# A change to a kernel

A Trainium2 kernel in Tile. Each change is traced through the code before it is run; then its result is given, and at the end why.

## The inputs

From the reference program:

~~~python
D_MODEL = 1024
BATCH = 1
SEQ = 256
DEPTH = 2
HEAD_DIM = 64
ROPE_THETA = 10000.0
Q_BLOCK = 128
LN_EPS = 1e-5
A_HEADS = 4
A_KV_RANK = 128
A_IDX_HEADS = 4
A_IDX_DIM = 64
A_TOPK_MAX = 256
B_HEADS = 4
B_BLOCK = 256
B_TOPK_BLOCKS = 3
C_HEADS = 8
C_KV_HEADS = 2
C_WINDOW = 128
N_BRANCH = 3
A_W = A_HEADS * HEAD_DIM
B_W = B_HEADS * HEAD_DIM
C_W = C_HEADS * HEAD_DIM
MIX_W = A_W + B_W + C_W
IN_SIZES = (A_W, A_KV_RANK, A_IDX_HEADS * A_IDX_DIM, A_IDX_DIM, A_IDX_HEADS,
            B_W, B_W, B_W,
            C_W, C_KV_HEADS * HEAD_DIM, C_KV_HEADS * HEAD_DIM,
            N_BRANCH * D_MODEL)
N_IN = sum(IN_SIZES)
N_EXPERTS = 16
N_GROUPS = 4
EXPERTS_PER_GROUP = N_EXPERTS // N_GROUPS
TOP_K = 2
D_EXPERT = 512
DN_ALPHA = (2 * DEPTH) ** 0.25
DN_BETA = (8 * DEPTH) ** -0.25
kernel_name = "hybrid_dsa_moba_swa_groupmoe_deepnorm"
_drawn_inputs = setup_inputs
def setup_inputs(seed: int = 0) -> dict:
    key = jax.random.key(seed)
    ks = jax.random.split(key, 20)
    nrm = lambda k, shape, scale: jax.random.normal(k, shape, jnp.float32) * scale
    w_branch = jnp.concatenate([
        nrm(ks[5], (DEPTH, A_W, D_MODEL), A_W ** -0.5),
        nrm(ks[6], (DEPTH, B_W, D_MODEL), B_W ** -0.5),
        nrm(ks[7], (DEPTH, C_W, D_MODEL), C_W ** -0.5)], axis=1)
    return {
        "x": nrm(ks[0], (BATCH, SEQ, D_MODEL), 1.0),
        "w_in": nrm(ks[1], (DEPTH, D_MODEL, N_IN), D_MODEL ** -0.5),
        "a_w_uk": nrm(ks[2], (DEPTH, A_KV_RANK, HEAD_DIM), A_KV_RANK ** -0.5),
        "a_w_uv": nrm(ks[3], (DEPTH, A_KV_RANK, HEAD_DIM), A_KV_RANK ** -0.5),
        "c_sinks": nrm(ks[4], (DEPTH, C_HEADS), 1.0),
        "w_branch": w_branch,
        "w_o": nrm(ks[8], (DEPTH, D_MODEL, D_MODEL), D_MODEL ** -0.5 * DN_BETA),
        "ln1_g": 1.0 + nrm(ks[9], (DEPTH, D_MODEL), 0.01),
        "ln1_b": nrm(ks[10], (DEPTH, D_MODEL), 0.01),
        "router_w": nrm(ks[11], (D_MODEL, N_EXPERTS), D_MODEL ** -0.5),
        "router_b": nrm(ks[12], (N_EXPERTS,), 0.01),
        "moe_w_gate": nrm(ks[13], (DEPTH, N_EXPERTS, D_MODEL, D_EXPERT), D_MODEL ** -0.5),
        "moe_w_up": nrm(ks[14], (DEPTH, N_EXPERTS, D_MODEL, D_EXPERT), D_MODEL ** -0.5),
        "moe_w_down": nrm(ks[15], (DEPTH, N_EXPERTS, D_EXPERT, D_MODEL), D_EXPERT ** -0.5 * DN_BETA),
        "ln2_g": 1.0 + nrm(ks[16], (DEPTH, D_MODEL), 0.01),
        "ln2_b": nrm(ks[17], (DEPTH, D_MODEL), 0.01),
    }
def setup_inputs(seed=0):
    import zlib
    import numpy as np
    out = dict(_drawn_inputs(seed))
    spreads = {}
    factors = {'c_sinks': 8.0, 'ln2_g': 2.929, 'ln2_b': 3.213}
    for name, (base, spread) in spreads.items():
        noise = np.random.default_rng([zlib.crc32(name.encode()), seed]).standard_normal(out[name].shape)
        drawn = base * np.exp(spread * noise) if base else spread * noise
        out[name] = __import__('jax').numpy.asarray(drawn.astype(out[name].dtype))
    for name, factor in factors.items():
        out[name] = (out[name] * factor).astype(out[name].dtype)
    return out
~~~

## The kernel

This version passes the check below. Parts that the changes do not touch are left out, as marked.

~~~python
# ... lines 1 to 5 stand in the diff
from concourse import mybir
from concourse._compat import with_exitstack
F32 = mybir.dt.float32
F32R = mybir.dt.float32r
I32 = mybir.dt.int32
AF = mybir.ActivationFunctionType
OP = mybir.AluOpType
AX = mybir.AxisListType
D = 1024
S = 256
T = 2
KD = D // 128
DEPTH = 2
HD = 64
NE = 16
DE = 512
CAP = 64
ALPHA = (2 * DEPTH) ** 0.25
EPS = 1e-5
NEG = -1.0e30
# ... lines 26 to 32 stand in the diff
          ("tri01", 128), ("upper", 128), ("cos", 128), ("sin", 128), ("iota", 64), ("rev4", 4),
          ("iota16", 16), ("nhalf", 1)]
CO = {}
_c = 0
# ... lines 37 to 40 left out
def make_consts():
# ... lines 42 to 60 left out
    put("iota", np.broadcast_to(np.arange(1, 65), (128, 64)))
    put("rev4", np.broadcast_to(4 - np.arange(4), (128, 4)))
    put("iota16", np.broadcast_to(np.arange(16), (128, 16)))
    put("nhalf", np.full((128, 1), -0.5))
    return c
# ... lines 66 to 72 stand in the diff
    big = ctx.enter_context(tc.tile_pool(name="big", bufs=nslots))
    wk = ctx.enter_context(tc.tile_pool(name="wk", bufs=nwork))
    sm = ctx.enter_context(tc.tile_pool(name="sm", bufs=2))
    pp = ctx.enter_context(tc.tile_pool(name="pp", bufs=1, space=bass.MemoryType.PSUM))
    ctx.enter_context(tc.manual_schedule())
    held = {"w": 0, "o": 0}
    target = {"o": 14}
    def slot(shape, dt, name, kind="o"):
        held[kind] += 1
        assert held["w"] + held["o"] <= nslots, (name, held)
        return big.tile(shape, dt, tag="s", name=name)
    def drop(n=1, kind="o"):
        held[kind] -= n
    def work(shape=(128, 512), dt=F32, name="wt"):
        return wk.tile(list(shape), dt, tag="w", name=name)
    def small(cols, name, dt=F32, p=128):
        return sm.tile([p, cols], dt, tag=name, name=name)
    def pmm(name="pm"):
        return pp.tile([128, 512], F32, tag="mm", name=name, bufs=4)
    def psc(name="ps"):
        return pp.tile([128, 512], F32, tag="sc", name=name, bufs=2)
    def ptp(name="pt"):
        return pp.tile([128, 512], F32, tag="tp", name=name, bufs=2)
# ... lines 96 to 121 left out
    def load_one():
        key, src, shape = loads[nxt[0]]
        nxt[0] += 1
        t = slot(shape, F32, "w_" + "_".join(map(str, key)), kind="w")
        nc.sync.dma_start(t, src)
        loaded[key] = t
    def pump():
        while nxt[0] < len(loads) and held["w"] < nslots - target["o"]:
            load_one()
    def get(key):
        while key not in loaded:
            load_one()
        return loaded.pop(key)
# ... lines 135 to 162 stand in the diff
    ident = cc("ident")
# ... lines 164 to 170 stand in the diff
            V.tensor_tensor(lo, src, hi.bitcast(F32), op=OP.subtract)
# ... lines 172 to 181 stand in the diff
        V.tensor_scalar(rs, mv[:, 1:2], EPS, None, op0=OP.add)
# ... lines 183 to 201 stand in the diff
        xh = slot([128, KD, S], F32R, "xh")
        xl = slot([128, KD, S], F32R, "xl")
        qk1 = slot([128, 8, S], F32, "qk1")
        qk2 = slot([128, 8, S], F32, "qk2")
        misc = slot([128, 2048], F32, "misc")
        oo = []
        th = []
        IQ, IK, QA, KA, CK = 0, 2, 3, 5, 6
# ... lines 210 to 212 left out
        am = misc[:, 1280:1664]
        iw = small(8, "iw").rearrange("p (t h) -> p t h", t=T)
        for j in range(4):
            p = ptp()
# ... lines 217 to 223 stand in the diff
        stages = [(c, q) for c in range(15) for q in range(4)]
        raw = {}
        staged = {}
        def stage(i):
# ... lines 228 to 238 left out
        def rope(dst, p, nh, t, dup=None):
            a, b = work(), work()
            n = nh * HD
            V.tensor_tensor(a[:, :n].rearrange("p (h d) -> p h d", h=nh), p.rearrange("p (h d) -> p h d", h=nh),
                            cosv[:, t, None, :].to_broadcast([128, nh, HD]), op=OP.mult)
            pv = p.rearrange("p (h s d) -> p h s d", h=nh, s=2)
            V.tensor_tensor(b[:, :n].rearrange("p (h s d) -> p h s d", h=nh, s=2), pv[:, :, ::-1, :],
                            sinv[:, t, None, :].rearrange("p o (s d) -> p o s d", s=2).to_broadcast([128, nh, 2, 32]),
                            op=OP.mult)
# ... lines 248 to 276 stand in the diff
            msk = cc("tri") if qb == 0 else cst[:, CO["zero"]:CO["zero"] + 256]
            for half in range(2):
                p = psc()
                r = slice(64 * half, 64 * half + 64)
                for j in range(2):
                    PE.matmul(p[:, nk * j:nk * j + nk], qk1[r, IQ + j, 128 * qb:128 * qb + 128],
                              qk1[r, IK, 0:nk], start=True, stop=True)
                r = work()
                A.activation(r[:, :2 * nk], p[:, :2 * nk], AF.Relu)
                for j in range(2):
# ... lines 287 to 293 stand in the diff
            amk = am[:, 0:128] if qb == 0 else am[:, 128:384]
            c01 = cc("tri01") if qb == 0 else cst[:, CO["one"]:CO["one"] + 256]
            for r in range(TOPK // 8):
# ... lines 297 to 321 stand in the diff
                PE.matmul(p[:, 128 * t:128 * t + 128], act[:, 128 * t:128 * t + 128],
                          uv[:, l].rearrange("p a d -> p (a d)"), start=True, stop=True)
# ... lines 324 to 365 stand in the diff
                for j, (q, k, msk, vc, snk, op_) in enumerate(heads):
                    PE.matmul(p[:, nk * j:nk * j + nk], q[rows_, 128 * qb:128 * qb + 128], k[rows_, 0:nk],
                              start=True, stop=True)
                sh = work(name="sc")
                mx = small(4, "mxu")
                for j, (q, k, msk, vc, snk, op_) in enumerate(heads):
                    V.tensor_tensor_reduce(sh[:, nk * j:nk * j + nk], p[:, nk * j:nk * j + nk], msk, 1.0,
                                           GONE if snk is None else sink8[:, l, snk + half:snk + half + 1],
                                           OP.add, OP.max, mx[:, j:j + 1])
# ... lines 375 to 398 stand in the diff
                for j in range(4):
                    PE.transpose(p2[:, 128 * j:128 * j + 128], s[half][:, 128 * j:128 * j + 128], ident)
# ... lines 401 to 407 stand in the diff
                for b in range(nb_):
                    for half in range(2):
                        c = vc[half]
                        PE.matmul(p3[64 * half:64 * half + 64, 128 * j:128 * j + 128], vt[:, b, c:c + 64],
                                  pts[half][:, nk * j + 128 * b:nk * j + 128 * b + 128],
                                  start=(b == 0), stop=(b == nb_ - 1))
            o0 = heads[0][5]
            if not oo:
                oo.extend(slot([128, KD, S], F32R, nm) for nm in ("oh", "ol"))
# ... lines 417 to 423 stand in the diff
        def heads_b(qb):
            m = cc("tri") if qb == 0 else cst[:, CO["zero"]:CO["zero"] + 256]
            return [(qk2[:, BQ + j], qk2[:, BK + j], m, (128 * j, 128 * j + 64), None, 2 + j) for j in range(2)]
        def heads_c(qb):
# ... lines 428 to 495 stand in the diff
            if i + LA < len(stages):
                stage(i + LA)
            nm, j = chunks[c]
            hl, n = staged.pop(i)
            if nm == "br":
                lh, ll = oo
            elif nm == "wo":
                lh, ll = mh, ml
            else:
                lh, ll = xh, xl
            first = q == 0 if nm != "br" else q < 3
            last = q == 3 if nm != "br" else q != 2
            if first:
                pa[c] = [pmm(), pmm()]
            for kk in range(2):
                k = 2 * q + kk
                for t in range(T):
                    ts = slice(128 * t, 128 * t + 128)
                    o = pa[c][t][:, :n]
                    PE.matmul(o, lh[:, k, ts], hl[:, 0, kk, :n], start=(first and kk == 0), stop=False)
# ... lines 516 to 521 stand in the diff
            ps = pa.pop(c)
            if nm == "in" and c < 5:
                pm[c] = ps
                done.add(c)
            elif nm == "in":
                g = c - 5
                if g % 2 == 0:
                    th.append(slot([128, 2, T, 512], F32, f"th{g // 2}"))
                for t in range(T):
                    A.activation(th[g // 2][:, g % 2, t], ps[t], AF.Tanh, scale=0.5)
            elif nm == "br":
                b = {0: 0, 1: 1, 3: 2}[q]
                g = 3 * j + b
                for t in range(T):
                    m = work(name="mg")
                    V.scalar_tensor_tensor(m, th[g // 2][:, g % 2, t], 1.0, ps[t], op0=OP.add, op1=OP.mult)
                    if b == 0:
                        mg[t] = m
                    else:
                        V.tensor_tensor(mg[t], mg[t], m, op=OP.add)
                if b == 2:
                    if j == 0:
# ... lines 544 to 578 stand in the diff
            for k in range(KD):
                PE.matmul(lg[:, NE * t:NE * t + NE], xT[t][k // 4][:, 128 * (k % 4):128 * (k % 4) + 128], rw[:, k],
                          start=(k == 0), stop=(k == KD - 1))
        xh = slot([128, T, KD, 128], F32R, "x1h")
        xl = slot([128, T, KD, 128], F32R, "x1l")
        sel = small(32, "sel")
# ... lines 585 to 591 stand in the diff
                        rb[:, None, :].to_broadcast([128, T, NE]), op=OP.add)
        s4 = sel.rearrange("p (g q) -> p g q", q=4)
        hi, lo = small(16, "hi"), small(16, "lo")
# ... lines 595 to 597 left out
        gs, g2, g3 = small(8, "gs"), small(8, "g2"), small(8, "g3")
# ... lines 599 to 601 left out
        V.tensor_tensor(g2, g2, g3, op=OP.max)
        V.tensor_tensor(gs, gs, g2, op=OP.add)
        gm = small(2, "gm")
        gs3, g23 = (z.rearrange("p (t g) -> p t g", t=T) for z in (gs, g2))
        V.tensor_reduce(gm, gs3, axis=AX.X, op=OP.max)
        V.tensor_tensor(g23, gs3, gm[:, :, None].to_broadcast([128, T, 4]), op=OP.is_equal)
        V.tensor_tensor(g23, g23, cc("rev4")[:, None, :].to_broadcast([128, T, 4]), op=OP.mult)
        V.tensor_reduce(gm, g23, axis=AX.X, op=OP.max)
# ... lines 610 to 619 left out
        V.tensor_scalar(msk, msk, GONE, None, op0=OP.is_equal)
# ... lines 621 to 628 left out
        comb = small(32, "comb")
        ssum = small(2, "ssum")
        V.tensor_tensor(comb, aff, msk, op=OP.mult)
        c3 = comb.rearrange("p (t e) -> p t e", t=T)
        V.tensor_reduce(ssum, c3, axis=AX.X, op=OP.add)
        V.reciprocal(ssum, ssum)
        V.tensor_tensor(c3, c3, ssum[:, :, None].to_broadcast([128, T, NE]), op=OP.mult)
        pos = small(32, "pos")
        V.scalar_tensor_tensor(pos, pc[:, 0:32], 1.0, msk, op0=OP.add, op1=OP.mult)
        fl = small(1, "fl", p=1)
# ... lines 639 to 654 stand in the diff
            for j in range(4):
                p = ptp()
                for kk in range(2):
# ... lines 658 to 682 stand in the diff
            y = ys.pop(p)
            for t in range(T):
                for h in range(2):
# ... lines 686 to 693 stand in the diff
                ws = [get((l, nm, 2 * p + a, hf)) for a in range(2)]
                for kk in range(4):
                    for a in range(2):
# ... lines 697 to 702 stand in the diff
            with tc.If(flag > 0):
                cov = small(32, "cov")
                ec, ce, o1, o2 = small(1, "ec"), small(2, "ce"), small(16, "o1"), small(16, "o2")
                xs, ht = [work(), work()], [work(), work()]
                ws = [work() for _ in range(4)]
                pg, pu = [pmm(), pmm()], [pmm(), pmm()]
                pt, po = [ptp(), ptp()], [psc(), psc()]
                V.scalar_tensor_tensor(cov, pos, float(cap), comb, op0=OP.is_gt, op1=OP.mult)
                V.memset(ec, 0.0)
                with tc.For_i(0, NE, 1) as e:
# ... lines 713 to 730 left out
                    for t in range(T):
# ... lines 732 to 736 left out
                        for k in range(4):
                            PE.transpose(pt[t][:, 128 * k:128 * k + 128], b[:, 128 * k:128 * k + 128], ident)
                        A.activation(ht[t], pt[t], AF.Copy, scale=0.5)
                    for n in range(2):
                        for k in range(4):
                            w = ws[k]
                            nc.sync.dma_start(w, moe_w_down[l].rearrange("e (p k) f -> e p k f", k=4)
                                              [bass.ds(e, 1), :, k, 512 * n:512 * n + 512]
                                              .rearrange("o p f -> p (o f)"))
# ... lines 746 to 752 stand in the diff
            up_("g", p, pg)
            a = work(name="tg")
            A.activation(a, pg, AF.Tanh, scale=0.5)
            V.scalar_tensor_tensor(a, a, 1.0, pg, op0=OP.add, op1=OP.mult)
            up_("u", p, pu)
            he = work(name="he")
# ... lines 759 to 775 stand in the diff
            pT = ptp()
            for k in range(4):
                PE.transpose(pT[:, 128 * k:128 * k + 128], he[:, 128 * k:128 * k + 128], ident)
            ht = work(name="ht")
            A.copy(ht, pT)
            pd = [pmm(), pmm()]
            for hf in range(2):
                ws = [get((l, "d", 2 * p + a, hf)) for a in range(2)]
                for kk in range(2):
                    k = 2 * hf + kk
                    for n in range(2):
                        for a in range(2):
                            PE.matmul(pd[n][64 * a:64 * a + 64], ht[:, 128 * k + 64 * a:128 * k + 64 * a + 64],
                                      ws[a][:, kk, 512 * n:512 * n + 512], start=(k == 0), stop=(k == 3))
                if p == 7:
                    target["o"] = 14
                put(2)
# ... lines 793 to 820 stand in the diff
        a = np.ascontiguousarray(inputs[name])
        arrays[f"in_{name}_dram"] = a
        args.append(nc.dram_tensor(f"in_{name}_dram", a.shape, mybir.dt.from_np(a.dtype), kind="ExternalInput").ap())
    for i, (shape, dtype) in enumerate(_OUTS):
        args.append(nc.dram_tensor(f"out_{i}_dram", shape, mybir.dt.from_np(np.dtype(dtype)),
# ... lines 826 to 830 left out
~~~

## The check

Each version is built for the chip and then run in the instruction-level simulator with its race detector on. The run must end, and the outputs must be finite and agree with the reference within bounds. A version can fail by a data race, a semaphore race, a deadlock, NaN or inf, wrong values, a read of memory that it has not written, or a refusal by the build. The simulator fills memory that was never written with NaN and refuses most reads of bytes that still belong to an earlier tile. Tile gives a tile its slot at its first write; tiles of one tag take their slots in the order in which the code first writes them, while other ready work may be reordered; a deadlock over slots is found when the kernel is built. The race detector takes semaphore waits and drains, with what follows from them, as order. Queue order serves between TensorE's matmuls and transposes, except in the row-tile case below; on another engine it does not order a compute instruction's write after an earlier compute instruction's read, whatever the distance. It also counts as data races, when nothing orders them, two engines on one PSUM bank and 32-partition quadrant, reads included; two matmuls from different row tiles of one tiling mode into one bank and quadrant; and two Pool instructions in which different Q7 cores both read or both write the same 16 partitions, the cores being counted from each operand's start partition. A wait on an engine's compute instruction covers its earlier compute instructions. Most reads of SBUF or PSUM bytes last written under another tensor's name are refused, padding included.

## Change 1, to the kernel above

~~~diff
--- before.py
+++ after.py
@@ -1,5 +1,6 @@
 import math
 from contextlib import ExitStack
+from functools import partial
 import numpy as np
 import concourse.bass as bass
 import concourse.tile as tile
@@ -26,7 +27,7 @@
 GONE = -3.0e38
 FAR = 3.0e38
 TOPK = 64
-NIN = 5316
+RATE = 0.8
 QKV_CHUNKS = [(384, 708), (0, 384), (708, 1220), (1220, 1732), (1732, 2244)]
 GATE0 = 2244
 CONSTS = [("ident", 128), ("zero", 128), ("tri", 128), ("prev", 128), ("tri2", 128), ("one", 128),
@@ -66,7 +67,7 @@
 @with_exitstack
 def kernel_body(ctx: ExitStack, tc: tile.TileContext, x, w_in, a_w_uk, a_w_uv, c_sinks, w_branch,
                       w_o, ln1_g, ln1_b, router_w, router_b, moe_w_gate, moe_w_up, moe_w_down,
-                      ln2_g, ln2_b, consts, out, depth=DEPTH, cap=CAP, nslots=21, nwork=12):
+                      ln2_g, ln2_b, consts, out, depth=DEPTH, cap=CAP, nslots=23, nwork=12):
     nc = tc.nc
     V, A, G, PE = nc.vector, nc.scalar, nc.gpsimd, nc.tensor
     cpool = ctx.enter_context(tc.tile_pool(name="cpool", bufs=1))
@@ -135,28 +136,31 @@
     def put(n=1):
         drop(n, "w")
         pump()
-    xt = slot([128, T, D], F32, "xt")
+    xt = [slot([128, T, D], F32, "xt")]
     xr = x[0].rearrange("(t p) d -> p t d", p=128)
     cst = cpool.tile([128, NCONST], F32, name="cst")
+    nc.scalar.dma_start(cst[:, :128], consts[:, :128])
     for t in range(T):
-        nc.sync.dma_start(xt[:, t], xr[:, t])
-    nc.scalar.dma_start(cst, consts)
-    pump()
-    rows = cpool.tile([8, D], F32, name="rows")
-    for l in range(DEPTH):
-        for j, r in enumerate((ln1_g, ln1_b, ln2_g, ln2_b)):
-            nc.scalar.dma_start(rows[4 * l + j:4 * l + j + 1, :], r[l:l + 1, :])
+        nc.sync.dma_start(xt[0][:, t], xr[:, t])
+    load_one()
+    load_one()
+    nc.sync.dma_start(cst[:, 128:], consts[:, 128:])
+    load_one()
+    load_one()
+    rows = cpool.tile([64, 128], F32, name="rows")
+    for j, r in enumerate((ln1_g, ln1_b, ln2_g, ln2_b)):
+        nc.sync.dma_start(rows[16 * j:16 * j + 16, :], r.rearrange("l (c d) -> (l c) d", c=8))
     sinks = cpool.tile([128, DEPTH, 8], F32, name="sinks")
-    nc.scalar.dma_start(sinks, bass.AP(tensor=c_sinks.tensor, offset=c_sinks.offset,
+    nc.sync.dma_start(sinks, bass.AP(tensor=c_sinks.tensor, offset=c_sinks.offset,
                                        ap=[[0, 128], [1, DEPTH * 8]]))
     rb = cpool.tile([128, NE], F32, name="rb")
-    nc.scalar.dma_start(rb, bass.AP(tensor=router_b.tensor, offset=router_b.offset, ap=[[0, 128], [1, NE]]))
+    nc.sync.dma_start(rb, bass.AP(tensor=router_b.tensor, offset=router_b.offset, ap=[[0, 128], [1, NE]]))
     rw = cpool.tile([128, KD, NE], F32, name="rw")
-    nc.scalar.dma_start(rw, router_w.rearrange("(k p) e -> p k e", p=128))
+    nc.sync.dma_start(rw, router_w.rearrange("(k p) e -> p k e", p=128))
     uv = cpool.tile([128, DEPTH, 2, HD], F32, name="uv")
     for l in range(DEPTH):
-        nc.scalar.dma_start(uv[:, l, 0, :], a_w_uk[l])
-        nc.scalar.dma_start(uv[:, l, 1, :], a_w_uv[l])
+        nc.sync.dma_start(uv[:, l, 0, :], a_w_uk[l])
+        nc.sync.dma_start(uv[:, l, 1, :], a_w_uv[l])
     def cc(name, n=None, p=128):
         w = dict(CONSTS)[name] if n is None else n
         return cst[:p, CO[name]:CO[name] + w]
@@ -164,7 +168,8 @@
     cosv = cc("cos").rearrange("p (t d) -> p t d", t=T)
     sinv = cc("sin").rearrange("p (t d) -> p t d", t=T)
     sink8 = cpool.tile([128, DEPTH, 8], F32, name="sink8")
-    V.tensor_scalar(sink8, sinks, 8.0, None, op0=OP.mult)
+    G.tensor_scalar(sink8, sinks, 8.0, None, op0=OP.mult)
+    pump()
     def split(hi, lo, src, scale=None):
         if scale is None:
             A.copy(hi, src)
@@ -172,10 +177,9 @@
         else:
             A.activation(hi, src, AF.Copy, scale=scale)
             V.scalar_tensor_tensor(lo, src, scale, hi.bitcast(F32), op0=OP.mult, op1=OP.subtract)
-    def layer_norm(t, r0):
-        st = small(12, "bn")
-        for h in range(2):
-            V.bn_stats(st[:, 6 * h:6 * h + 6], xt[:, t, 512 * h:512 * h + 512])
+    def ln_stats(st, t, h):
+        V.bn_stats(st[:, 6 * h:6 * h + 6], xt[0][:, t, 512 * h:512 * h + 512])
+    def ln_scale(st):
         mv = small(2, "mv")
         V.bn_aggr(mv, st)
         rs = small(1, "rs")
@@ -183,19 +187,20 @@
         rstd = small(1, "rstd")
         G.tensor_tensor(rstd, rs, cc("nhalf"), op=OP.pow)
         return mv, rstd
-    def ln_rows(r, mk):
+    def ln_rows(j, l, mk):
         res = []
         for h in range(2):
             p = mk()
-            PE.matmul(p, ident[0:8, r:r + 1].to_broadcast([8, 128]), rows[:, 512 * h:512 * h + 512],
-                      start=True, stop=True)
+            for c in range(4):
+                r = 16 * j + 8 * l + 4 * h + c
+                PE.matmul(p[:, 128 * c:128 * c + 128], ident[0:64, r:r + 1].to_broadcast([64, 128]), rows,
+                          start=True, stop=True)
             res.append(p)
         return res
-    def ln_apply(t, mv, rstd, gp, bp):
-        for h in range(2):
-            s = xt[:, t, 512 * h:512 * h + 512]
-            V.scalar_tensor_tensor(s, s, mv[:, 0:1], gp[h], op0=OP.subtract, op1=OP.mult)
-            V.scalar_tensor_tensor(s, s, rstd, bp[h], op0=OP.mult, op1=OP.add)
+    def ln_apply(t, h, mv, rstd, gp, bp):
+        s = xt[0][:, t, 512 * h:512 * h + 512]
+        V.scalar_tensor_tensor(s, s, mv[:, 0:1], gp[h], op0=OP.subtract, op1=OP.mult)
+        V.scalar_tensor_tensor(s, s, rstd, bp[h], op0=OP.mult, op1=OP.add)
     def mixer(l):
         target["o"] = 14
         pump()
@@ -217,7 +222,7 @@
             for kk in range(2):
                 for t in range(T):
                     PE.transpose(p[:, 256 * kk + 128 * t:256 * kk + 128 * t + 128],
-                                 xt[:, t, 128 * (2 * j + kk):128 * (2 * j + kk) + 128], ident)
+                                 xt[0][:, t, 128 * (2 * j + kk):128 * (2 * j + kk) + 128], ident)
             split(xh[:, 2 * j:2 * j + 2].rearrange("p k t -> p (k t)"),
                   xl[:, 2 * j:2 * j + 2].rearrange("p k t -> p (k t)"), p)
         chunks = [("in", i) for i in range(11)] + [("br", 0), ("br", 1), ("wo", 0), ("wo", 1)]
@@ -248,29 +253,30 @@
             av, bv = (z[:, :n].rearrange("p (h d) -> p h d", h=nh) for z in (a, b))
             if dup:
                 av, bv = (z[:, :, None, :].to_broadcast([128, nh, dup, HD]) for z in (av, bv))
-                V.tensor_tensor(dst.rearrange("p (h u d) -> p h u d", h=nh, u=dup), av, bv, op=OP.add)
+                G.tensor_tensor(dst.rearrange("p (h u d) -> p h u d", h=nh, u=dup), av, bv, op=OP.add)
             else:
-                V.tensor_tensor(dst.rearrange("p (h d) -> p h d", h=nh), av, bv, op=OP.add)
+                G.tensor_tensor(dst.rearrange("p (h d) -> p h d", h=nh), av, bv, op=OP.add)
         def to_heads(dst, toks, n):
-            for j in range(0, n, 2):
-                m = min(2, n - j)
-                p = ptp()
-                for i in range(m):
-                    for t in range(T):
-                        PE.transpose(p[:, 256 * i + 128 * t:256 * i + 128 * t + 128],
-                                     toks[t][:, 128 * (j + i):128 * (j + i) + 128], ident)
-                A.copy(dst[:, j:j + m].rearrange("p k t -> p (k t)"), p[:, :256 * m])
+            p = ptp()
+            for i in range(n):
+                for t in range(T):
+                    PE.transpose(p[:, 256 * i + 128 * t:256 * i + 128 * t + 128],
+                                 toks[t][:, 128 * i:128 * i + 128], ident)
+            A.copy(dst.rearrange("p k t -> p (k t)"), p[:, :256 * n])
         pm = {}
         def prep0():
             tk = [work(), work()]
             for t in range(T):
                 p = pm[0][t]
                 rope(tk[t][:, 0:256], p[:, 0:256], 4, t)
+                V.tensor_copy(iw[:, t], p[:, 320:324])
+                yield .7, 1
                 rope(tk[t][:, 256:384], p[:, 256:320], 1, t, dup=2)
-                V.tensor_copy(iw[:, t], p[:, 320:324])
-                yield
-            to_heads(qk1[:, IQ:IQ + 3], tk, 3)
-            yield
+                yield .4, 1
+            yield 0, 1
+            to_heads(qk1[:, IQ:IQ + 2], tk, 2)
+            to_heads(qk1[:, IK:IK + 1], [z[:, 256:384] for z in tk], 1)
+            yield 0, 2
         def index(qb):
             nk = 128 * (qb + 1)
             acc = sco[:, 0:128] if qb == 0 else sco[:, 128:384]
@@ -287,7 +293,7 @@
                     h = 2 * j + half
                     V.scalar_tensor_tensor(acc, r[:, nk * j:nk * j + nk], iw[:, qb, h:h + 1],
                                            msk if h == 0 else acc, op0=OP.mult, op1=OP.add)
-                yield
+                yield .4 * (qb + 1), 1
         def topk(qb):
             nk = 128 * (qb + 1)
             acc = sco[:, 0:128] if qb == 0 else sco[:, 128:384]
@@ -297,25 +303,25 @@
                 mx = small(8, "mx")
                 V.max(mx, acc)
                 V.match_replace(acc, mx, acc, GONE)
-                yield
+                yield .4 + .35 * qb, 1
             V.scalar_tensor_tensor(amk, acc, GONE, c01, op0=OP.is_equal, op1=OP.mult)
             V.tensor_scalar(amk, amk, -NEG, NEG, op0=OP.mult, op1=OP.add)
-            yield
+            yield .4, 2
         def prep1():
             tk = [work(), work()]
             for t in range(T):
                 p = pm[1][t]
+                A.copy(tk[t][:, 256:384], p[:, 256:384])
                 rope(tk[t][:, 0:256], p[:, 0:256], 4, t)
-                V.tensor_copy(tk[t][:, 256:384], p[:, 256:384])
-                yield
-            to_heads(qk1[:, QA:QA + 2], tk, 2)
-            yield
+                yield .7, 1
             act = work()
             p = ptp()
             for t in range(T):
                 PE.transpose(p[:, 128 * t:128 * t + 128], tk[t][:, 256:384], ident)
             A.copy(act[:, :256], p[:, :256])
-            yield
+            yield 0, 1
+            to_heads(qk1[:, QA:QA + 2], tk, 2)
+            yield 0, 1
             p = ptp()
             ka = work()
             for t in range(T):
@@ -324,42 +330,47 @@
             for t in range(T):
                 rope(ka[:, 128 * t:128 * t + 128], p[:, 128 * t:128 * t + 64], 1, t, dup=2)
                 A.copy(vt[:, t, 384:448], p[:, 128 * t + 64:128 * t + 128])
-            yield
+            yield .8, 3
             to_heads(qk1[:, KA:KA + 1], [ka[:, 0:128], ka[:, 128:256]], 1)
-            yield
+            yield 0, 1
         def prep2():
             tk = [work(), work()]
-            for t in range(T):
-                rope(tk[t], pm[2][t], 8, t)
-                yield
+            for j in range(2):
+                for t in range(T):
+                    rope(tk[t][:, 256 * j:256 * j + 256], pm[2][t][:, 256 * j:256 * j + 256], 4, t)
+                    yield .7, 1
+            yield 0, 1
             to_heads(qk2[:, BQ:BQ + 2], tk, 2)
-            yield
+            yield 0, 1
             to_heads(qk2[:, BK:BK + 2], [z[:, 256:512] for z in tk], 2)
-            yield
+            yield 0, 1
         def prep3():
             tk = [work(), work()]
             for t in range(T):
                 A.copy(vt[:, t, 0:256], pm[3][t][:, 0:256])
                 rope(tk[t][:, 0:256], pm[3][t][:, 256:512], 4, t)
-                yield
+                yield .7, 1
+            yield 0, 1
             to_heads(qk2[:, CQ:CQ + 2], tk, 2)
-            yield
+            yield 0, 1
         def prep4():
             tk = [work(), work()]
             for t in range(T):
                 p = pm[4][t]
-                rope(tk[t][:, 0:256], p[:, 0:256], 4, t)
                 rope(tk[t][:, 256:512], p[:, 256:384], 2, t, dup=2)
                 A.copy(vt[:, t, 256:384], p[:, 384:512])
-                yield
+                yield .4, 1
+                rope(tk[t][:, 0:256], p[:, 0:256], 4, t)
+                yield .7, 1
+            to_heads(qk1[:, CK:CK + 2], [z[:, 256:512] for z in tk], 2)
+            yield 0, 1
             to_heads(qk2[:, CQ + 2:CQ + 4], tk, 2)
-            yield
-            to_heads(qk1[:, CK:CK + 2], [z[:, 256:512] for z in tk], 2)
-            yield
+            yield 0, 2
         def unit(qb, heads):
             nk = 128 * (qb + 1)
             n = len(heads)
-            s, rc = [], []
+            s, su, es = [], [], [None, None]
+            h0 = heads[0][4]
             for half in range(2):
                 p = psc()
                 rows_ = slice(64 * half, 64 * half + 64)
@@ -375,24 +386,24 @@
                 nb = small(4, "nb")
                 V.tensor_scalar(nb[:, :n], mx[:, :n], -0.125, None, op0=OP.mult)
                 s.append(sh)
-                su = small(4, "su")
+                su.append(small(4, f"su{half}"))
                 for j in range(n):
                     A.activation(sh[:, nk * j:nk * j + nk], sh[:, nk * j:nk * j + nk], AF.Exp, bias=nb[:, j:j + 1],
-                                 scale=0.125, accum_out=su[:, j:j + 1])
-                h0 = heads[0][4]
+                                 scale=0.125, accum_out=su[half][:, j:j + 1])
                 if h0 is not None:
-                    es = small(4, "es")
-                    V.tensor_tensor(es[:, :n], sinks.rearrange("p l (j s) -> p l j s", s=2)[:, l, h0 // 2:h0 // 2 + n, half],
+                    es[half] = small(4, f"es{half}")
+                    V.tensor_tensor(es[half][:, :n],
+                                    sinks.rearrange("p l (j s) -> p l j s", s=2)[:, l, h0 // 2:h0 // 2 + n, half],
                                     nb[:, :n], op=OP.add)
-                    A.activation(es[:, :n], es[:, :n], AF.Exp)
-                yield
+                    A.activation(es[half][:, :n], es[half][:, :n], AF.Exp)
+                yield .8, 1 + half
+            for half in range(2):
                 if h0 is not None:
-                    V.tensor_tensor(su[:, :n], su[:, :n], es[:, :n], op=OP.add)
-                V.reciprocal(su[:, :n], su[:, :n])
-                for j in range(n):
-                    V.tensor_scalar(sh[:, nk * j:nk * j + nk], sh[:, nk * j:nk * j + nk], su[:, j:j + 1], None,
-                                    op0=OP.mult)
-            yield
+                    V.tensor_tensor(su[half][:, :n], su[half][:, :n], es[half][:, :n], op=OP.add)
+                V.reciprocal(su[half][:, :n], su[half][:, :n])
+                sv = s[half][:, :nk * n].rearrange("p (j k) -> p j k", j=n)
+                G.tensor_tensor(sv, sv, su[half][:, :n, None].to_broadcast([128, n, nk]), op=OP.mult)
+                yield .2, 1 + half
             pts = []
             for half in range(2):
                 p2 = ptp()
@@ -401,7 +412,7 @@
                 pt = work(name="pT")
                 A.copy(pt, p2)
                 pts.append(pt)
-            yield
+                yield 0, 1 + half
             p3 = ptp()
             nb_ = nk // 128
             for j, (q, k, msk, vc, snk, op_) in enumerate(heads):
@@ -417,7 +428,7 @@
             oh, ol = oo
             split(oh[:, o0:o0 + n, 128 * qb:128 * qb + 128], ol[:, o0:o0 + n, 128 * qb:128 * qb + 128],
                   p3[:, :128 * n].rearrange("p (j t) -> p j t", j=n))
-            yield
+            yield .5, 1
         def heads_a(qb):
             m = am[:, 0:128] if qb == 0 else am[:, 128:384]
             return [(qk1[:, QA + j], qk1[:, KA], m, (384, 384), None, j) for j in range(2)]
@@ -428,68 +439,68 @@
             m = cc("tri") if qb == 0 else cst[:, CO["prev"]:CO["prev"] + 256]
             return [(qk2[:, CQ + j], qk1[:, CK + j // 2], m, (256 + 64 * (j // 2),) * 2, 2 * j, 4 + j)
                     for j in range(4)]
-        def units():
-            return [unit(1, heads_b(1)), unit(0, heads_c(0)), unit(1, heads_c(1)[:2]), unit(1, heads_c(1)[2:]),
-                    unit(0, heads_a(0) + heads_b(0)), unit(1, heads_a(1))]
-        def seq(*gens):
-            for g in gens:
-                yield from g
-        def pipe(gens, depth=3):
-            live = []
-            gens = list(gens)
-            while gens or live:
-                if gens and len(live) < depth:
-                    live.insert(0, gens.pop(0))
-                for g in reversed(list(live)):
-                    try:
-                        next(g)
-                    except StopIteration:
-                        live.remove(g)
-                    yield
         done = set()
-        def main_tasks():
-            yield 0, prep0()
-            yield 0, seq(index(0), index(1), mark("index"))
-            for c, f in ((1, prep1), (2, prep2), (3, prep3), (4, prep4)):
-                yield c, f()
-            u = units()
-            yield 4, pipe(u[:4], 2)
-            yield "topk", pipe(u[4:], 2)
-        def side_tasks():
-            yield "index", topk(0)
-            yield "index", seq(topk(1), mark("topk"))
         def mark(what):
             done.add(what)
             return
             yield
+        def seq(*gens):
+            for g in gens:
+                yield from g
         class Track:
             def __init__(self, tasks):
-                self.tasks = list(tasks)
-            def step(self):
-                while self.tasks:
+                self.tasks, self.at = list(tasks), 0
+            def step(self, now):
+                while self.tasks and self.at <= now:
                     need, g = self.tasks[0]
                     if need not in done:
-                        return False
+                        return None
                     try:
-                        next(g)
-                        return True
+                        cost, gap = next(g)
+                        self.at = now + gap
+                        return cost
                     except StopIteration:
                         self.tasks.pop(0)
-                return False
-        tracks = [Track(main_tasks()), Track(side_tasks())]
-        def fill():
-            return any([t.step() for t in tracks])
+                return None
+        us = [("p3", unit(1, heads_b(1))), ("p4", unit(0, heads_c(0))), ("p4", unit(1, heads_c(1)[:2])),
+              ("p4", unit(1, heads_c(1)[2:])), ("topk", unit(0, heads_a(0) + heads_b(0))),
+              ("topk", unit(1, heads_a(1)))]
+        tracks = [Track([(0, prep0()), (0, seq(index(0), index(1), mark("index"))), (1, prep1()), (2, prep2()),
+                         (3, seq(prep3(), mark("p3"))), (4, seq(prep4(), mark("p4")))]),
+                  Track(us[0::2]), Track(us[1::2]),
+                  Track([("index", topk(0)), ("index", seq(topk(1), mark("topk")))])]
+        clock = [0, 0.0]
+        def fill(rate=RATE):
+            clock[0] += 1
+            clock[1] = min(clock[1] + rate, 1.0)
+            for t in tracks:
+                if clock[1] > 0:
+                    c = t.step(clock[0])
+                    clock[1] -= c or 0
         LA = 2
+        late = [0]
+        later = {}
         for i in range(LA):
             stage(i)
         pa = {}
         mg = {}
+        st, gb = [], []
+        def merged(mg, j, h2, mh, ml):
+            p = ptp()
+            for kk in range(2):
+                for t in range(T):
+                    PE.transpose(p[:, 256 * kk + 128 * t:256 * kk + 128 * t + 128],
+                                 mg[t][:, 128 * (2 * h2 + kk):128 * (2 * h2 + kk) + 128], ident)
+            k0 = 4 * j + 2 * h2
+            split(mh[:, k0:k0 + 2].rearrange("p k t -> p (k t)"),
+                  ml[:, k0:k0 + 2].rearrange("p k t -> p (k t)"), p, scale=0.5)
         mh = ml = None
         for i, (c, q) in enumerate(stages):
             if c == 11 and q == 0:
-                while fill():
-                    pass
-                assert not any(t.tasks for t in tracks)
+                while any(t.tasks for t in tracks):
+                    fill(9.0)
+                    late[0] += 1
+                print("late steps", late)
                 drop(2 + 2 + 1)
                 target["o"] = 11
                 pump()
@@ -516,6 +527,8 @@
                     PE.matmul(o, ll[:, k, ts], hl[:, 0, kk, :n], start=False, stop=False)
                     PE.matmul(o, lh[:, k, ts], hl[:, 1, kk, :n], start=False, stop=(last and kk == 1))
                 fill()
+                for f in later.pop((i, kk), ()):
+                    f()
             drop()
             if not last:
                 continue
@@ -544,35 +557,37 @@
                         mh = slot([128, KD, S], F32R, "mh")
                         ml = slot([128, KD, S], F32R, "ml")
                     for h2 in range(2):
-                        p = ptp()
-                        for kk in range(2):
-                            for t in range(T):
-                                PE.transpose(p[:, 256 * kk + 128 * t:256 * kk + 128 * t + 128],
-                                             mg[t][:, 128 * (2 * h2 + kk):128 * (2 * h2 + kk) + 128], ident)
-                        k0 = 4 * j + 2 * h2
-                        split(mh[:, k0:k0 + 2].rearrange("p k t -> p (k t)"),
-                              ml[:, k0:k0 + 2].rearrange("p k t -> p (k t)"), p, scale=0.5)
+                        later.setdefault((i + 2, h2), []).append(partial(merged, mg, j, h2, mh, ml))
+                    mg = {}
                     if j == 1:
                         drop(2 + 3)
                         target["o"] = 6
                         pump()
             else:
                 for t in range(T):
-                    s = xt[:, t, 512 * j:512 * j + 512]
+                    s = xt[0][:, t, 512 * j:512 * j + 512]
                     V.scalar_tensor_tensor(s, s, ALPHA, ps[t], op0=OP.mult, op1=OP.add)
+                    if j == 0:
+                        st.append(small(12, f"bn{t}"))
+                    ln_stats(st[t], t, j)
+                if j == 0:
+                    later[(i + 1, 1)] = [lambda: gb.append(ln_rows(0, l, psc))]
+                    later[(i + 2, 1)] = [lambda: gb.append(ln_rows(1, l, ptp))]
         drop(2)
-        st = [layer_norm(t, 4 * l) for t in range(T)]
-        gp, bp = ln_rows(4 * l, psc), ln_rows(4 * l + 1, ptp)
+        sc = [ln_scale(st[t]) for t in range(T)]
         for t in range(T):
-            ln_apply(t, *st[t], gp, bp)
+            for h in range(2):
+                ln_apply(t, h, *sc[t], *gb)
     def moe(l):
+        target["o"] = 3
+        pump()
         xT = [[work() for _ in range(2)] for _ in range(T)]
         lg = pmm()
         for t in range(T):
             for j in range(2):
                 p = ptp()
                 for kk in range(4):
-                    PE.transpose(p[:, 128 * kk:128 * kk + 128], xt[:, t, 128 * (4 * j + kk):128 * (4 * j + kk) + 128],
+                    PE.transpose(p[:, 128 * kk:128 * kk + 128], xt[0][:, t, 128 * (4 * j + kk):128 * (4 * j + kk) + 128],
                                  ident)
                 (A.copy if j else V.tensor_copy)(xT[t][j], p)
         for t in range(T):
@@ -585,7 +600,7 @@
         aff = small(32, "aff")
         A.activation(aff, lg[:, :32], AF.Exp, scale=-1.0)
         for t in range(T):
-            A.copy(xh[:, t].rearrange("p k q -> p q k"), xt[:, t].rearrange("p (q k) -> p q k", k=KD))
+            A.copy(xh[:, t].rearrange("p k q -> p q k"), xt[0][:, t].rearrange("p (q k) -> p q k", k=KD))
         V.tensor_scalar(aff, aff, 1.0, None, op0=OP.add)
         V.reciprocal(aff, aff)
         V.tensor_tensor(sel.rearrange("p (t e) -> p t e", t=T), aff.rearrange("p (t e) -> p t e", t=T),
@@ -639,16 +654,18 @@
         V.tensor_reduce(fl, pc[0:1, 32:48], axis=AX.X, op=OP.max)
         fi = small(1, "fi", dt=I32, p=1)
         V.tensor_scalar(fi, fl, float(cap), None, op0=OP.is_gt)
-        Sx = slot([128, T, NE, 64], F32R, "Sx")
+        for t in range(T):
+            V.tensor_tensor(xl[:, t].rearrange("p k q -> p q k"), xt[0][:, t].rearrange("p (q k) -> p q k", k=KD),
+                            xh[:, t].rearrange("p k q -> p q k").bitcast(F32), op=OP.subtract)
+        drop()
+        xt[0] = None
+        Sx = {}
         def onehot(q):
-            V.tensor_tensor(Sx[:, :, 4 * q:4 * q + 4].rearrange("p t e s -> p t e s"),
-                            cc("iota")[:, None, None, :].to_broadcast([128, T, 4, 64]),
+            Sx[q] = work((128, T, 4, 64), F32R, name="Sx")
+            V.tensor_tensor(Sx[q], cc("iota")[:, None, None, :].to_broadcast([128, T, 4, 64]),
                             pos.rearrange("p (t e) -> p t e", t=T)[:, :, 4 * q:4 * q + 4, None].to_broadcast([128, T, 4, 64]),
                             op=OP.is_equal)
         onehot(0)
-        for t in range(T):
-            V.tensor_tensor(xl[:, t].rearrange("p k q -> p q k"), xt[:, t].rearrange("p (q k) -> p q k", k=KD),
-                            xh[:, t].rearrange("p k q -> p q k").bitcast(F32), op=OP.subtract)
         xe = {}
         def gather(q):
             xe[q] = slot([128, KD, 256], F32, "xe")
@@ -658,25 +675,28 @@
                     k = 2 * j + kk
                     o = p[:, 256 * kk:256 * kk + 256]
                     for t in range(T):
-                        r = Sx[:, t, 4 * q:4 * q + 4].rearrange("p e s -> p (e s)")
+                        r = Sx[q][:, t].rearrange("p e s -> p (e s)")
                         PE.matmul(o, xh[:, t, k], r, start=(t == 0), stop=False)
                         PE.matmul(o, xl[:, t, k], r, start=False, stop=(t == T - 1))
                 A.copy(xe[q][:, 2 * j:2 * j + 2].rearrange("p k s -> p (k s)"), p)
         gather(0)
-        for q in range(1, 4):
-            onehot(q)
-        for t in range(T):
-            V.tensor_scalar(xt[:, t], xt[:, t], ALPHA, None, op0=OP.mult)
-        pcs = ptp()
-        for p in range(NE // 2):
-            for t in range(T):
-                PE.matmul(pcs[:, 16 * p:16 * p + 16],
-                          Sx[:, t, 2 * p:2 * p + 2].rearrange("p e s -> p (e s)").bitcast(F32),
-                          comb[:, NE * t:NE * t + NE], start=(t == 0), stop=(t == T - 1))
-        cs = small(8, "cs")
-        V.tensor_scalar(cs[0:64], pcs[0:64, 0:128:18], 0.5, None, op0=OP.mult)
-        V.tensor_scalar(cs[64:128], pcs[64:128, 1:128:18], 0.5, None, op0=OP.mult)
-        ys = {}
+        def slot_weights(p):
+            pcs = ptp()
+            for a in range(2):
+                for t in range(T):
+                    PE.matmul(pcs[64 * a:64 * a + 64, 0:1], Sx[p // 2][:, t, 2 * (p % 2) + a].bitcast(F32),
+                              comb[:, NE * t + 2 * p + a:NE * t + 2 * p + a + 1], start=(t == 0), stop=(t == T - 1))
+            cs = small(1, "cs")
+            V.tensor_scalar(cs, pcs[:, 0:1], 0.5, None, op0=OP.mult)
+            return cs
+        def accumulator():
+            xt[0] = slot([128, T, D], F32, "acc")
+            for t in range(T):
+                a = xt[0][:, t].rearrange("p (q k) -> p q k", k=KD)
+                h, lo_ = (z[:, t].rearrange("p k q -> p q k").bitcast(F32) for z in (xh, xl))
+                V.tensor_tensor(a, h, lo_, op=OP.add)
+                V.tensor_scalar(xt[0][:, t], xt[0][:, t], ALPHA, None, op0=OP.mult)
+        ys, st2 = {}, []
         sts = {}
         def scatter(p):
             st = sts.pop(p)
@@ -686,8 +706,12 @@
                     o = psc()
                     PE.matmul(o, st[:, 128 * t:128 * t + 128], y[h][0], start=True, stop=False)
                     PE.matmul(o, st[:, 128 * t:128 * t + 128], y[h][1], start=False, stop=True)
-                    s = xt[:, t, 512 * h:512 * h + 512]
+                    s = xt[0][:, t, 512 * h:512 * h + 512]
                     V.tensor_tensor(s, s, o, op=OP.add)
+                    if p == 7:
+                        if h == 0:
+                            st2.append(small(12, f"bn{t}"))
+                        ln_stats(st2[t], t, h)
         def up_(nm, p, o):
             q = p // 2
             for hf in range(2):
@@ -697,6 +721,8 @@
                         c0 = 64 * (2 * (p % 2) + a)
                         PE.matmul(o[64 * a:64 * a + 64], xe[q][:, 4 * hf + kk, c0:c0 + 64], ws[a][:, kk],
                                   start=(hf == 0 and kk == 0), stop=(hf == 1 and kk == 3))
+                if p == 0:
+                    target["o"] = 4
                 put(2)
         def over():
             flag = nc.values_load(fi[0:1, 0:1], min_val=0, max_val=1)
@@ -746,7 +772,7 @@
                             for t in range(T):
                                 PE.matmul(po[t], ht[t][:, 128 * k:128 * k + 128], w, start=(k == 0), stop=(k == 3))
                         for t in range(T):
-                            s = xt[:, t, 512 * n:512 * n + 512]
+                            s = xt[0][:, t, 512 * n:512 * n + 512]
                             V.scalar_tensor_tensor(s, po[t], ce[:, t:t + 1], s, op0=OP.mult, op1=OP.add)
         for p in range(NE // 2):
             pg, pu = pmm(), pmm()
@@ -759,17 +785,22 @@
             V.tensor_tensor(he.rearrange("p (k q) -> p q k", k=4), a.rearrange("p (q k) -> p q k", k=4),
                             pu.rearrange("p (q k) -> p q k", k=4), op=OP.mult)
             if p == 0:
+                target["o"] = 4
+                accumulator()
                 over()
             if p % 2 == 1:
                 drop()
                 if p < 7:
+                    onehot((p + 1) // 2)
                     gather((p + 1) // 2)
             if p > 0:
                 scatter(p - 1)
             pS = ptp()
             for t in range(T):
                 PE.transpose(pS[:, 128 * t:128 * t + 128],
-                             Sx[:, t, 2 * p:2 * p + 2].rearrange("p e s -> p (e s)").bitcast(F32), ident)
+                             Sx[p // 2][:, t, 2 * (p % 2):2 * (p % 2) + 2].rearrange("p e s -> p (e s)").bitcast(F32),
+                             ident)
+            cs = slot_weights(p)
             st = work(dt=F32R, name="st")
             A.copy(st[:, :256], pS[:, :256])
             sts[p] = st
@@ -793,28 +824,30 @@
             y = []
             for n in range(2):
                 yh, yl = work(dt=F32R, name="yh"), work(dt=F32R, name="yl")
-                A.activation(yh, pd[n], AF.Copy, scale=cs[:, p:p + 1])
-                V.scalar_tensor_tensor(yl, pd[n], cs[:, p:p + 1], yh.bitcast(F32), op0=OP.mult, op1=OP.subtract)
+                A.activation(yh, pd[n], AF.Copy, scale=cs)
+                V.scalar_tensor_tensor(yl, pd[n], cs, yh.bitcast(F32), op0=OP.mult, op1=OP.subtract)
                 y.append((yh, yl))
             ys[p] = y
         scatter(7)
-        drop(3)
-        st = [layer_norm(t, 4 * l + 2) for t in range(T)]
-        gp, bp = ln_rows(4 * l + 2, pmm), ln_rows(4 * l + 3, pmm)
+        drop(2)
+        sc = [ln_scale(st2[t]) for t in range(T)]
+        gb = ln_rows(2, l, pmm), ln_rows(3, l, pmm)
         for t in range(T):
-            ln_apply(t, *st[t], gp, bp)
+            for h in range(2):
+                ln_apply(t, h, *sc[t], *gb)
+                if l == depth - 1:
+                    nc.sync.dma_start(out[0].rearrange("(t p) d -> p t d", p=128)[:, t, 512 * h:512 * h + 512],
+                                      xt[0][:, t, 512 * h:512 * h + 512])
     for l in range(depth):
         mixer(l)
         moe(l)
-    for t in range(T):
-        nc.sync.dma_start(out[0].rearrange("(t p) d -> p t d", p=128)[:, t], xt[:, t])
 _INS = ['x', 'w_in', 'a_w_uk', 'a_w_uv', 'c_sinks', 'w_branch', 'w_o', 'ln1_g', 'ln1_b', 'router_w',
         'router_b', 'moe_w_gate', 'moe_w_up', 'moe_w_down', 'ln2_g', 'ln2_b']
 _OUTS = [((1, S, D), 'float32')]
 def kernel(**inputs):
     import concourse.bacc as _bacc
     from concourse.bass_utils import run_bass_kernel_spmd as _run
-    nc = _bacc.Bacc("TRN2", target_bir_lowering=False, num_devices=1)
+    nc = _bacc.Bacc("TRN2", target_bir_lowering=False, num_devices=1, dynamic_dma_scratch_size=1024)
     arrays, args = {}, []
     inputs = dict(inputs, consts=make_consts())
     for name in _INS + ['consts']:
~~~

### Trace

1. Hunks, in order.
- `partial` import; `NIN` becomes `RATE`; `nslots` 21→23.
- Prologue: `xt` becomes a list, `cst` loads in two DMAs, `rows` is [64,128], loads move to sync, `sink8` moves to Pool.
- Layer norm is split into stats, scale and apply; `ln_rows` does four K=64 matmuls per bank.
- `rope` adds go to Pool, `to_heads` takes one `tp` bank, yields carry (cost, gap).
- `unit`: tags `su0/1`, `es0/1`; normalisation on Pool.
- Four `Track`s under a budget; `merged` and `ln_rows` are deferred through `later`.
- MoE: `Sx` moves from a slot to `work` tiles, `xt` is dropped and rebuilt by `accumulator`, `slot_weights` runs per pair, stats sit inside `scatter(7)`, output leaves by halves.
- DMA scratch is 1024.

2. Space. Slots are 8 KiB each (`[128, KD, S]` F32 = 8192 B), so growth is 16384. `rows` falls from 4096 to 512 B, −3584. With small tags padded to 32 B and two buffers, `su` adds 64, `es` 64, `bn` 128. Net growth is about 13056 B. Scratch falls from 16384 to 1024, giving back 15360. The old version fitted, so the new one fits with at least about 2.3 KB spare. As a check in full: 188416 + 24576 + 7700 (cpool) + roughly 4000 (sm) = 224692, against 229376 − 1024 = 228352. Every printed DMA is issued from sync or scalar, and SWDGE rings are the only user of the carveout that the Trainium skill (SBUF) names.

3. `rows`. `"l (c d) -> (l c) d", c=8` gives 16 rows, written at 16j; 4×16 = 64 rows, all written. The read row is 16j+8l+4h+c; the largest is 48+8+4+3 = 63. The stationary operand is a step-0 broadcast of an ident column over 64 partitions, so each output row is `rows[r]`. Does `start=True` four times in one bank damage anything? It clears written bits, not data, and each group is a single matmul, so the four blocks survive.

4. Pool operands. `rope` adds read `a`, `b` (SBUF work) and write `tk` or `ka` (SBUF); `sv` and `su` are SBUF; `sinks` is SBUF. No PSUM operand reaches Pool. All start at partition 0, so each Q7 core stays on its own 16 partitions. Cross-engine and reuse dependencies go through Tile's tracking; there is no critical section.

5. Could PSUM `mm` (4 banks) starve? Chunk c holds two banks until its prep reads are emitted, and chunk c+2 starts eight fills after chunk c ends. Fill n is 2i+kk+1; chunk 0 is done after fill 8.
- prep0: fills 9 to 12 read pm[0]; heads at 14, gap 2; index(0) at 16, 17; index(1) at 18, 19. Chunk 2 starts before fill 17: closed.
- prep1: fills 20, 21 read pm[1]; chunk 3 starts at fill 25. `ka` at 24 with gap 3, `KA` at 27.
- prep2: fills 28, 29, 30, 31; chunk 4 starts before fill 33. This is the tightest.
- prep3: 35, 36, against 41. prep4: 41 to 44, against 49.

Can the budget skip track 0? A step needs a positive budget and the largest single cost is 0.8, so the remainder stays above −0.8 and +0.8 makes it positive. Track 0 steps first, so the table holds.

6. Data readiness of units. `p3` is marked at fill 39, after BQ/BK (33, 34) and vt 0:256. `p4` comes at 48. Track 1's `heads_a(0)+heads_b(0)` follows a `p4` unit, and track 2's `heads_a(1)` does too, so prep1's `KA` and vt 384:448 precede them. `am` is gated by `topk`.

7. Small and work buffers. Two unit tracks hold one `su0` each, and bufs is 2. A unit holds at most `s`×2 and `pts`×2; two units make 8. While prep4 runs (4 work tiles), only track 1 runs units, as track 2 needs `p4`. Within 12.

8. Deferred work. `br` 0 ends at i=47, so `merged` runs at (49,0),(49,1). `br` 1 ends at 51, so at (53,0) and (53,1), writing k 4,5 and 6,7. `wo` reads k 4,5 at i=54. `mg = {}` rebinds while `partial` keeps the old dict, so 4 to 6 work tiles are live. `ln_rows(0)` at 56 takes both `sc` banks and `ln_rows(1)` at 57 both `tp` banks; does anything else need those before `ln_apply`? All tracks drained at i=44 and the last `merged` was at 53. Nothing printed does.

9. MoE slots. Target 3 allows w=20; xt, xh, xl make 23. The drop comes after the last `xt` read (the `xl` subtract). `xe` makes 23. In `up_("g",0)` target becomes 4 before `put(2)`, so w=19; `accumulator` gives o=4, total 23. At p=7 `xe` is dropped and target is 14: w goes 17, 15. After `drop(2)`, o=1. Mixer 1: o=6, total 21; two staged tiles reach at most 23 even if one load feeds two stages (the stage body is left out). w then drains to 9 before `oo` and `th`, and 9+14 = 23.

10. `Sx[q]`. Expert 4(p//2)+2(p%2)+a = 2p+a matches `comb`'s column. Both column-tile groups of `pcs` lie in separate quadrants. Written by `onehot`, read by gather, transpose and weights in p=2q, 2q+1. At odd p the live tiles are at most Sx 2, y 4, st, he: 8. In `over()`: Sx, he, and eight named tiles make 10; lines 713 to 736 hold at least `b`, partly unseen. Two extra would be exactly 12.

11. `accumulator` rebuilds x from xh+xl before `over` and before any `scatter`, then scales by ALPHA. The error is the low part's rounding only. Stats for layer norm 2 are taken after the p=7 add; `st2[t]` is appended at h=0. `ln_rows(2)` and `(3)` use four `mm` banks, `pd` of p=7 being read already. `l == depth - 1` writes all four output quarters.

12. Forecast. No fault was found. The riskiest places are the work count in `over()` and pm[2]'s release at fill 31 against fill 33; the latter closes by track 0 stepping first at `for t in tracks`. The riskiest new access is the rebuild from `xh`, `xl`. The version should pass.

Verdict before the run: it passes the check (chance of passing: 77 in 100).

### Result

The version passed the check.

## Why change 1 passed

A near version read memory that it had not written, or went out of bounds:

~~~text
RuntimeError: Attempt to read data for sbuf tensor qk2_117 (id: 26) accessed memory that's potentially conflicting with
  - hl_395 (line 84, id: 66)
~~~

From that version to this one:

~~~diff
--- before.py
+++ after.py
@@ -463,9 +463,9 @@
                         self.tasks.pop(0)
                 return None
-        us = [(3, unit(1, heads_b(1))), (4, unit(0, heads_c(0))), (4, unit(1, heads_c(1)[:2])),
-              (4, unit(1, heads_c(1)[2:])), ("topk", unit(0, heads_a(0) + heads_b(0))),
+        us = [("p3", unit(1, heads_b(1))), ("p4", unit(0, heads_c(0))), ("p4", unit(1, heads_c(1)[:2])),
+              ("p4", unit(1, heads_c(1)[2:])), ("topk", unit(0, heads_a(0) + heads_b(0))),
               ("topk", unit(1, heads_a(1)))]
         tracks = [Track([(0, prep0()), (0, seq(index(0), index(1), mark("index"))), (1, prep1()), (2, prep2()),
-                         (3, prep3()), (4, prep4())]),
+                         (3, seq(prep3(), mark("p3"))), (4, seq(prep4(), mark("p4")))]),
                   Track(us[0::2]), Track(us[1::2]),
                   Track([("index", topk(0)), ("index", seq(topk(1), mark("topk")))])]
~~~

The likeliest break was a unit reading head tiles before they are prepared, because units now run on their own tracks beside the preparation. In program order a read traced before its write gets the slot's older bytes, and no semaphore repairs that.

`unit(1, heads_b(1))` reads `qk2[:, BQ + j]` and `qk2[:, BK + j]`. By the printed yields, prep2's ropes fall at fills 28 to 31, BQ is written at fill 33 and BK at fill 34. Chunk 3 enters `done` after fill 32.

The near version gated this unit on `3`. At fill 33 track 0 writes BQ at cost 0, then track 1 may start the unit and read BK, one fill early. That pair is likely, since the message names only `qk2_117` and `hl_395`, the latter likely an earlier tenant of the slot. The check's rule, shown in the message, refuses such a read.

Now `(3, seq(prep3(), mark("p3")))` adds `"p3"` only after prep3 ends, at fill 39. Track 0 is sequential, so BQ, BK and `vt` 0:256 are already written. `mark("p4")` likewise covers `CK` and the last `CQ` heads, at fill 48.

On a chip. No chip run of this version is shown, and a pass in the simulator leaves that open.

The trace in hindsight. Step 6 decided it: it put `p3` at fill 39, after BQ and BK at 33 and 34, which is what the near version lacked. Step 12 did not list that gate among its riskiest places.

Step 9 counts one staged tile too few in "two staged tiles reach at most 23", though its bound held. `stage(0)` and `stage(1)` precede the loop, and `stage(i + LA)` runs before `staged.pop(i)` and the closing `drop()`, so three can be held. 21 + 3 is 24 unless a stage releases a weight; that body is left out. The pass shows that the slot assertion held. Step 10 is loose in placing gather's read of `Sx[q]` at p=2q, 2q+1: `gather((p + 1) // 2)` runs at odd p, so at p=2q−1, and `gather(0)` runs before the loop; its count of two `Sx` tiles at odd p already allows for that.

Step 9's drain of w to 9 and step 10's count inside `over()` rested partly on left-out lines. The build settles both for these shapes, as well as the space sum of step 2.

To carry over. When consumers move from one sequential schedule to parallel tracks, check that each gate is set after the producer's last write is traced, not when the producer's own input becomes ready.
